# A change to a kernel

A Trainium2 kernel in Tile. Each change is traced through the code before it is run; then its result is given, and at the end why.

## The inputs

From the reference program:

~~~python
D_MODEL = 2048
BATCH = 1
SEQ = 256
DEPTH = 2
CHUNK = 64
Q_BLOCK = 128
HEAD_DIM = 128
N_HEADS = D_MODEL // HEAD_DIM
SB_HEADS = N_HEADS // 2
DIFF_HEADS = N_HEADS - SB_HEADS
SB_DIM = HEAD_DIM
DIFF_QK_DIM = HEAD_DIM // 2
DIFF_V_DIM = HEAD_DIM
ROT_DIM = DIFF_QK_DIM // 4
ROPE_THETA = 500000.0
SB_WIDTH = SB_HEADS * SB_DIM
DIFF_QK_WIDTH = DIFF_HEADS * 2 * DIFF_QK_DIM
DIFF_V_WIDTH = DIFF_HEADS * DIFF_V_DIM
MIX_WIDTH = SB_WIDTH + DIFF_V_WIDTH
IN_WIDTH = 3 * SB_WIDTH + 2 * DIFF_QK_WIDTH + DIFF_V_WIDTH
D_FF = (-(-8 * D_MODEL // 3) + 255) // 256 * 256
EPS = 1e-6
kernel_name = "stickbreak_diffattn_hybrid_encoder"
_drawn_inputs = setup_inputs
def setup_inputs(seed: int = 0) -> dict:
    key = jax.random.key(seed)
    ks = jax.random.split(key, 16)
    f32 = jnp.float32
    def nrm(k, shape, fan_in):
        return jax.random.normal(k, shape, f32) * (fan_in ** -0.5)
    def gain(k, shape):
        return 1.0 + 0.02 * jax.random.normal(k, shape, f32)
    return {
        "x": jax.random.normal(ks[0], (BATCH, SEQ, D_MODEL), f32),
        "w_in": nrm(ks[1], (DEPTH, D_MODEL, IN_WIDTH), D_MODEL),
        "w_o": nrm(ks[2], (DEPTH, MIX_WIDTH, D_MODEL), MIX_WIDTH),
        "sb_out_norm": gain(ks[3], (DEPTH, SB_HEADS, SB_DIM)),
        "diff_subln": gain(ks[4], (DEPTH, DIFF_HEADS, DIFF_V_DIM)),
        "lambda_q1": 0.1 * jax.random.normal(ks[5], (DEPTH, DIFF_QK_DIM), f32),
        "lambda_k1": 0.1 * jax.random.normal(ks[6], (DEPTH, DIFF_QK_DIM), f32),
        "lambda_q2": 0.1 * jax.random.normal(ks[7], (DEPTH, DIFF_QK_DIM), f32),
        "lambda_k2": 0.1 * jax.random.normal(ks[8], (DEPTH, DIFF_QK_DIM), f32),
        "pre_mix_norm": gain(ks[9], (DEPTH, D_MODEL)),
        "post_mix_norm": gain(ks[10], (DEPTH, D_MODEL)),
        "pre_ffn_norm": gain(ks[11], (DEPTH, D_MODEL)),
        "post_ffn_norm": gain(ks[12], (DEPTH, D_MODEL)),
        "w_gate": nrm(ks[13], (DEPTH, D_MODEL, D_FF), D_MODEL),
        "w_up": nrm(ks[14], (DEPTH, D_MODEL, D_FF), D_MODEL),
        "w_down": nrm(ks[15], (DEPTH, D_FF, D_MODEL), D_FF),
    }
def setup_inputs(seed=0):
    import zlib
    import numpy as np
    out = dict(_drawn_inputs(seed))
    spreads = {}
    factors = {'sb_out_norm': 3.381, 'diff_subln': 4.005, 'post_ffn_norm': 3.664}
    for name, (base, spread) in spreads.items():
        noise = np.random.default_rng([zlib.crc32(name.encode()), seed]).standard_normal(out[name].shape)
        drawn = base * np.exp(spread * noise) if base else spread * noise
        out[name] = __import__('jax').numpy.asarray(drawn.astype(out[name].dtype))
    for name, factor in factors.items():
        out[name] = (out[name] * factor).astype(out[name].dtype)
    return out
~~~

## The kernel

This version passes the check below. Parts that the changes do not touch are left out, as marked.

~~~python
import math
from contextlib import ExitStack, nullcontext
import concourse.bass as bass
import concourse.tile as tile
from concourse import mybir
from concourse._compat import with_exitstack
from concourse.masks import make_identity
F32 = mybir.dt.float32
F32R = mybir.dt.float32r
BF16 = mybir.dt.bfloat16
AF = mybir.ActivationFunctionType
ALU = mybir.AluOpType
AX = mybir.AxisListType
PSUM = bass.MemoryType.PSUM
P = 128
D = 2048
S = 256
L = 2
NT = S // P
KT = D // P
NH = 8
FF = 5632
CW = 512
EPS = 1e-6
NEG = -1e30
LOOKAHEAD = 4
# ... lines 27 to 32 stand in the diff
LAST_O = (3, 7)
O_SEVEN = (5, 6)
PAIRS = ((6, 8), (10, 7), (9, 0), (11, 2), (1, 3), (4, 5))
IN_SEVEN = (4, 5)
IN_ORDER = (0, 1, 4, 2, 5, 3, 6, 7)
IN_NOW = ((), IN_SEVEN, IN_SEVEN, IN_SEVEN, IN_SEVEN, ())
# ... lines 39 to 58 left out
FORESEEN_PER_LAYER = [(c, kp) for c in FORESEEN for kp in FORESEEN[c]]
# ... lines 60 to 63 left out
def weight_order():
    order = []
# ... lines 66 to 68 left out
    plan = []
    sevens, plain, own = set(), set(), set()
    for l in range(L):
# ... lines 72 to 78 left out
        order_o = [(c, kp) for kp in KP_O for c in (0, 1)]
        order_o += [(c, kp) for kp in LATE_O for c in (2, 3)] + [(c, kp) for c in (2, 3) for kp in LAST_O]
        lay["order_o"] = order_o
        for c, kp in order_o:
# ... lines 83 to 99 left out
def weights_laid_out(inputs):
    import numpy as np
    order = weight_order()[0]
    out = np.empty((len(order), P, 2 * CW), np.float32)
    for o, (name, l, kp, c) in zip(out, order):
# ... lines 105 to 132 left out
def kernel_body(
    ctx: ExitStack,
# ... lines 135 to 143 left out
    x_columns: bass.AP,
    gain_columns: bass.AP,
    weights_in_turn: bass.AP,
# ... lines 147 to 156 stand in the diff
        return ps.tile([P, CW], F32, tag="b", bufs=3, name=name)
    def last_bank(name):
        return ps.tile([P, CW], F32, tag="o", bufs=1, name=name)
    def four_banks(odd, names):
        makers = (bank, bank, bank, last_bank) if odd else (acc_bank,) * 4
        return [make(n) for make, n in zip(makers, names)]
    order, plan, sevens, plain, own = weight_order()
    stream = [weights_in_turn[i].rearrange("p (k n) -> p k n", k=2) for i in range(len(order))]
# ... lines 165 to 196 left out
        return tc.issue_after(next(load.ins for j, load in reversed(usual) if j <= i - LEAD))
    sums = {}
    foreseen, found, thirds = {}, {}, []
    def foresee(l):
        jobs = [plan[l]["up"][c, kp] for c, kp in FORESEEN_PER_LAYER]
        tiles = {}
# ... lines 203 to 210 left out
        for n, i in enumerate(jobs):
            tiles[i] = [x_pool[0].tile([P, 2, CW], F32, tag="W", bufs=2 * len(jobs), name=f"{q}{i}") for q in ("Gf", "Tf")]
# ... lines 213 to 249 left out
    def mixed_weights(i):
        g, u = raws[i - 1], raws[i]
        hi = wpool.tile([P, 2, CW], F32R, tag="hi", bufs=6, name=f"hi{i}")
        lo = wpool.tile([P, 2, CW], F32R, tag="lo", bufs=6, name=f"lo{i}")
        if i in own:
            th = wpool.tile([P, 2, CW], F32R, tag="hi", bufs=6, name=f"Th{i}")
            tl = wpool.tile([P, 2, CW], F32R, tag="lo", bufs=6, name=f"Tl{i}")
# ... lines 257 to 292 left out
            hi = wpool.tile([P, 2, CW], F32R, tag="hi", bufs=6, name=f"hi{i}")
            nc.scalar.activation(hi, raw, AF.Copy)
            lo = wpool.tile([P, 2, CW], F32R, tag="lo", bufs=6, name=f"lo{i}")
# ... lines 296 to 311 left out
    def weights(i, ahead):
        feed(i + 1 + ahead)
        return ready[i]
# ... lines 315 to 326 left out
        cols = slice(h * D // 2, (h + 1) * D // 2)
# ... lines 328 to 334 left out
    rooms = ctx.enter_context(tc.tile_pool(name="rooms", bufs=4, side="right", reuse_waits="tile"))
# ... lines 336 to 340 left out
    def new_x_pool(nm):
        if x_pool[0] is not None:
            x_pool[0].release()
        x_pool[0] = tc.alloc_tile_pool(name=nm, bufs=1, side="right", reuse_waits="tile")
        return x_pool[0]
    new_x_pool("x0")
    idle = wpool.tile([P, CW], BF16, tag="lo", bufs=6, name="idle")
# ... lines 348 to 376 left out
    def lambdas():
# ... lines 378 to 392 left out
        for l in range(L):
# ... lines 394 to 396 left out
            for q in range(2):
                col = lamsign[:, l, 2 * q + 1 : 2 * q + 2]
# ... lines 399 to 420 left out
    def transposed(t, g0, tiles, cols=range(4)):
        for cg in cols:
            pb = acc_bank(f"xT_ps{t}_{cg}")
            for j in range(4):
                k = cg * 4 + j
                nc.tensor.transpose(pb[:, j * P : (j + 1) * P], x_part(t, k * P, P), ident)
            for j in range(4):
                k = cg * 4 + j
                rounded = nc.scalar.activation(
                    tiles[k][:, 0, t * P : (t + 1) * P], pb[:, j * P : (j + 1) * P], AF.Copy, scale=gains[:, g0 + k : g0 + k + 1]
                )
            for j in range(4):
                k = cg * 4 + j
                rest = nc.vector.scalar_tensor_tensor(
                    out=tiles[k][:, 1, t * P : (t + 1) * P],
                    in0=pb[:, j * P : (j + 1) * P],
                    scalar=gains[:, g0 + k : g0 + k + 1],
                    in1=tiles[k][:, 0, t * P : (t + 1) * P].bitcast(F32),
                    op0=ALU.mult,
# ... lines 440 to 445 stand in the diff
        ss = small.tile([P, 1], F32, tag="ssx", name=f"ssx_{nm}_{t}")
        part = small.tile([P, 4], F32, tag="ssp", name=f"ssp_{nm}_{t}")
        for h in range(4):
            if parts is None:
                junk = pool.tile([P, CW], F32, tag="t2", name=f"junk_{nm}_{t}_{h}")
                nc.scalar.activation(junk, x_part(t, h * CW, CW), AF.Square, accum_out=part[:, h : h + 1])
            else:
                nc.scalar.activation(parts[h], parts[h], AF.Square, accum_out=part[:, h : h + 1])
        nc.vector.tensor_reduce(out=ss, in_=part, axis=AX.X, op=ALU.add)
# ... lines 455 to 474 left out
    def tick():
        clock[0] += 1
        for e in list(running):
            if e[0] <= clock[0]:
                try:
                    n = next(e[1])
                    e[0] = clock[0] + (PACE if n is None else n)
                except StopIteration:
                    running.remove(e)
# ... lines 484 to 501 stand in the diff
        if c % 2 == 0:
            mg[t, c // 2] = pool.tile([P, 2, CW], F32, tag="qk", bufs=4, name=f"mg_{nm}_{t}_{c}")
        m = mg[t, c // 2][:, c % 2, :]
        nc.vector.tensor_tensor(out=m, in0=acc, in1=gpost[:, c * CW : (c + 1) * CW], op=ALU.mult)
    def evac_sum(pool, acc, mg, ssm, gpost, c, t, nm, summed=False):
        m = mg[t, c // 2][:, c % 2, :]
        if summed:
            junk = pool.tile([P, CW], F32, tag="t2", name=f"jm_{nm}_{t}_{c}")
            nc.scalar.activation(junk, acc, AF.Square, accum_out=ssm[t][:, c : c + 1])
            nc.vector.tensor_tensor(out=m, in0=acc, in1=gpost[:, c * CW : (c + 1) * CW], op=ALU.mult)
            return
        nc.vector.tensor_tensor(out=m, in0=acc, in1=m, op=shared_sign(t, c % 2))
        junk = pool.tile([P, CW], F32, tag="t2", name=f"jm_{nm}_{t}_{c}")
        nc.scalar.activation(junk, m, AF.Square, accum_out=ssm[t][:, c : c + 1])
        nc.vector.tensor_tensor(out=m, in0=m, in1=gpost[:, c * CW : (c + 1) * CW], op=ALU.mult)
    def rescale(mg, ssm, t, nm, then=None, newest=None):
        halves = newest is not None
        tot = small.tile([P, 6], F32, tag="tot", name=f"tot_{nm}_{t}")
        three, most, half, ms, u, r = (tot[:, j : j + 1] for j in range(6))
        fourth = ssm[t][:, 3:4]
        nc.vector.tensor_reduce(out=three, in_=ssm[t][:, 0:3], axis=AX.X, op=ALU.add)
        nc.vector.tensor_scalar(out=most, in0=three, scalar1=1.0 / D, scalar2=EPS, op0=ALU.mult, op1=ALU.add)
        nc.vector.tensor_scalar(out=half, in0=three, scalar1=-0.5 / D, scalar2=-0.5 * EPS, op0=ALU.mult, op1=ALU.add)
        nc.scalar.activation(u, fourth, AF.Ln, scale=1.0 / D, bias=most)
        nc.scalar.activation(r, u, AF.Exp, scale=-0.5)
        nc.vector.tensor_scalar(out=ms, in0=fourth, scalar1=-0.5 / D, scalar2=half, op0=ALU.mult, op1=ALU.add)
        newton(r, u, ms)
# ... lines 529 to 535 stand in the diff
            nc.tensor.matmul(xb, turned, mg[t, 0][:, 0, :], start=False, stop=True)
        for c in range(4):
            if halves and c == 0:
                continue
            if halves and c == 3:
                for a in (0, CW // 2):
                    sl = x_part(t, c * CW + a, CW // 2)
                    nc.vector.scalar_tensor_tensor(
                        out=sl, in0=mg[t, 1][:, 1, a : a + CW // 2], scalar=r, in1=sl, op0=ALU.mult, op1=ALU.add
                    )
                    nc.sync.dma_start(ov[t][:, c * CW + a : c * CW + a + CW // 2], sl)
                continue
            sl = x_part(t, c * CW, CW)
            nc.vector.scalar_tensor_tensor(
                out=sl, in0=mg[t, c // 2][:, c % 2, :], scalar=r, in1=sl, op0=ALU.mult, op1=ALU.add
            )
            if then is not None:
                then(t, c)
        if halves:
            nc.scalar.copy(first, xb)
            nc.scalar.dma_start(ov[t][:, 0:CW], first)
    def store(t, c):
        cols = slice(c * CW, (c + 1) * CW)
        nc.sync.dma_start(ov[t][:, cols], x_part(t, c * CW, CW))
    def norm_pair(pool, ob, mix, mixed, h0, gcol, nm):
# ... lines 561 to 576 left out
        if nm[0] == "d":
            both = early_room([P, 2, 2, S], f"mix_{nm}", F32R)
        for j in range(2):
            mix[h0 + j] = both[:, j] if nm[0] == "d" else pool.tile([P, 2, S], F32R, tag="mixs", bufs=NH, name=f"mix_{nm}_{j}")
# ... lines 581 to 596 left out
    def attend(pool, kind, l, g, st, mix, mixed):
        for hp in range(2):
# ... lines 599 to 604 left out
            for j in range(2):
                cols = slice((2 * hp + j) * P, (2 * hp + j + 1) * P)
# ... lines 607 to 614 left out
            g0 = (64 if kind == "sb" else 80) + l * NH + h0
# ... lines 616 to 672 left out
    def diff_weights(pool, l, g, st, j):
        q, k = st["q"], st["k"]
        for hp in range(2):
# ... lines 676 to 737 left out
            if hp not in st["pT"]:
                st["pT"][hp] = pool.tile([P, 2 * (S + P)], F32, tag="w", bufs=3, name=f"pT_{l}_{g}_{hp}")
            w = st["pT"][hp]
# ... lines 741 to 743 left out
            st["w"][hp, j] = tuple(wj[:, b * P : (b + 1) * P] for b in range(3))
        st["scored"] += 1
    def rotate(pool, tok, t, nm):
# ... lines 747 to 750 left out
            return rope_sb[:, t, a:b].unsqueeze(1).to_broadcast([P, NH, b - a])
        eng = nc.gpsimd
        eng.tensor_tensor(out=ra, in0=v16, in1=table(0, 16), op=ALU.mult)
# ... lines 754 to 759 stand in the diff
            kp = len(xr)
            xr.append(pool.tile([P, 2, S], F32, tag="tok", name=f"xr{kp}"))
            nc.sync.dma_start(xr[kp], x_columns[:, 2 * kp : 2 * kp + 2, :])
        opened = []
        def split(k):
            g, src = gains[:, k : k + 1], xr[k // 2][:, k % 2, :]
            if k == 0:
                with tc.high_priority(offset=URGENT):
                    opened.append(nc.vector.tensor_scalar(out=xT[k][:, 0, :], in0=src, scalar1=g, scalar2=None, op0=ALU.mult))
            else:
                nc.scalar.activation(xT[k][:, 0, :], src, AF.Copy, scale=g)
            nc.vector.scalar_tensor_tensor(
                out=xT[k][:, 1, :], in0=src, scalar=g, in1=xT[k][:, 0, :].bitcast(F32), op0=ALU.mult, op1=ALU.subtract
# ... lines 773 to 777 left out
        both = []
# ... lines 779 to 781 left out
                wpool.tile([P, 2, CW], F32R, tag="hi", bufs=6, name=f"hi{i}"),
                wpool.tile([P, 2, CW], F32R, tag="lo", bufs=6, name=f"lo{i}"),
            ))
            raws.append(both[i][0])
        for kk in range(2):
# ... lines 787 to 790 left out
        for kk in range(2):
            split(kk)
            for raw, hi, lo in both:
                nc.scalar.activation(hi[:, kk, :], raw[:, kk, :], AF.Copy)
                with tc.issue_after(opened[0].ins):
                    nc.vector.tensor_tensor(out=lo[:, kk, :], in0=raw[:, kk, :], in1=hi[:, kk, :].bitcast(F32), op=ALU.subtract)
        for i in range(2):
            ready[i] = both[i][1:]
        fed[0] = 2
        for kp in range(KT // 2):
            if kp:
                split(2 * kp)
                split(2 * kp + 1)
# ... lines 804 to 811 stand in the diff
                next(stats)
            if kp >= 4 and kp - 4 < len(IN_SEVEN):
                sums_of(IN_SEVEN[kp - 4])
    def first_stats(pool, rs):
        parts = []
        for t in range(NT):
            for h in range(0, 4, 2):
                both = early_room([P, 2, CW], f"x0_{t}_{h}")
                for j in (h, h + 1):
                    parts.append(both[:, j - h, :])
                    nc.sync.dma_start(parts[-1], xv[t][:, j * CW : (j + 1) * CW])
                if t == 1 and h == 2:
                    late_constants(pool)
                    rs += [inv_rms(u, pool, "in0", parts[4 * u : 4 * u + 4]) for u in range(NT)]
                    scales(rs)
                yield
    def scales(rs):
        for t in range(NT):
# ... lines 830 to 843 stand in the diff
            st = tiles[2 * kp + kk]
            nc.vector.tensor_tensor(out=f[:, kk, :], in0=st[:, 0, :].bitcast(F32), in1=st[:, 1, :].bitcast(F32), op=ALU.add)
        return token_sums(pool, spool, bufs, f[:, 0, 0:P], f[:, 1, 0:P], f[:, 0, P:S], f[:, 1, P:S], f"{nm}_{kp}", **kw)
    def mixer_in(pool, l, rs, xT, mix, mixed):
# ... lines 848 to 850 left out
        def sums_of(kp):
            forms[kp] = pair_forms(pool, pool.sums, len(IN_SEVEN), xT, kp, f"in{l}")
        for n, cc in enumerate(PAIRS):
            banks = four_banks(n == 0, [f"in{l}_{c}_{t}" for t in range(NT) for c in cc])
            mine = IN_NOW[n]
            w, toks = None, {}
            def settle(t):
                with tc.high_priority(offset=URGENT):
                    for col, c in enumerate(cc):
# ... lines 860 to 864 left out
                        st = heads.setdefault((kind // 3, g), {"w": {}, "pT": {}, "scored": 0})
                        if kind in (2, 5):
                            if t == 0:
                                st["half"] = pool.tile([P, NT, CW], F32, tag="v", bufs=2, name=f"v{l}_{c}")
# ... lines 869 to 878 left out
            def flip(c, toks):
                kind, g = divmod(c, 2)
                st = heads[kind // 3, g]
                before = {(0, 0): (1, 0), (0, 1): (1, 1)}.get((kind // 3, g))
# ... lines 883 to 895 left out
                if "qdone" in st and "kdone" in st:
                    if kind < 3:
                        start(stick_weights(pool, l, g, st))
                        start(attend(pool, "sb", l, g, st, mix, mixed))
                    else:
                        for j in range(2):
                            start(diff_weights(pool, l, g, st, j), 1 + 3 * j)
                        start(attend(pool, "df", l, g, st, mix, mixed))
            if n == 0 and l == 0:
                opening(pool, banks, xT, first_stats(pool, rs), sums_of, settle)
                start(lambdas())
            else:
                kps = IN_ORDER if n else tuple(range(KT // 2))
                extra = None
# ... lines 910 to 916 stand in the diff
                    if kp in mine:
                        if extra is None:
                            assert math.inf not in taken
                            extra = four_banks(True, [f"{q}_in{l}_{n}" for q in ("p1", "p6", "p7", "q5")])
                        seven_in(banks, extra, forms[kp], xT, l, cc, kp, kp == mine[0], kp == mine[-1])
                        if kp == mine[-1]:
                            burst[:] = None, clock[0] + SETTLE
                            w = pool.tile([P, 4, CW], F32, tag="gpost", bufs=1, name=f"w{l}_{n}")
                            with tc.high_priority(offset=URGENT):
                                shared_part(extra, [w[:, i, :] for i in range(4)])
                            if n + 1 < len(PAIRS) and IN_NOW[n + 1]:
                                burst[0] = clock[0] + 4 * (len(kps) - 1 - j) + 4 * IN_ORDER.index(IN_NOW[n + 1][0])
                            else:
# ... lines 930 to 940 stand in the diff
                            eight_in(banks, xT, l, cc, kp, (t,), first, last)
                            if last:
                                settle(t)
                    else:
                        eight_in(banks, xT, l, cc, kp, range(NT), first, last)
                    if j == 0 and n == len(PAIRS) - 1:
                        xs[:] = [[late_room([P, D // 2], f"x{l}_{t}_{h}") for h in range(2)] for t in range(NT)]
# ... lines 948 to 951 left out
            for c in cc:
                if c // 2 not in (2, 5):
                    start(flip(c, toks), wait if c // 2 < 3 else wait + 18)
                    wait += 3
    def seven_in(banks, extra, sums, xT, l, cc, kp, first, last):
        hi, lo = weights(plan[l]["in"][cc[0], kp], LOOKAHEAD)
        m = weights(plan[l]["in"][cc[1], kp], LOOKAHEAD)
        seven_products(banks, extra, sums, *pair_blocks(xT, kp), hi, lo, m, first, last)
    def pair_blocks(tiles, kp):
        e, o = tiles[2 * kp], tiles[2 * kp + 1]
        return (e[:, 0, 0:P], e[:, 1, 0:P]), (o[:, 0, 0:P], o[:, 1, 0:P]), (o[:, 0, P:S], o[:, 1, P:S])
    def load_gain(pool, v, nm, gp=None):
        if gp is None:
            gp = pool.tile([P, D], F32, tag="gpost", bufs=1, name=f"gpost_{nm}")
# ... lines 966 to 978 stand in the diff
        nc.vector.tensor_tensor(out=s[:, 1, :], in0=s[:, 0, :], in1=a11, op=ALU.subtract)
        nc.vector.tensor_tensor(out=s[:, 2, :], in0=a11, in1=a21, op=ALU.subtract)
        nc.vector.tensor_tensor(out=s[:, 3, :], in0=a12, in1=s[:, 1, :], op=ALU.subtract)
        if spool is None:
            both = late_room([P, 2, 4, P], f"ss{nm}", F32R)
            sh, sl = both[:, 0], both[:, 1]
        else:
            sh = spool.tile([P, 4, P], F32R, tag=tags[0], bufs=bufs, name=f"sh{nm}")
            sl = spool.tile([P, 4, P], F32R, tag=tags[1], bufs=bufs, name=f"sl{nm}")
        nc.scalar.activation(sh, s, AF.Copy)
        nc.vector.tensor_tensor(out=sl, in0=s, in1=sh.bitcast(F32), op=ALU.subtract)
        return [(sh[:, j, :], sl[:, j, :]) for j in range(4)]
    def seven_products(banks, extra, sums, a11, a12, a22, hi, lo, m, first, last):
# ... lines 992 to 1013 left out
    def shared_sign(t, col):
        return ALU.subtract if (t, col) == (1, 0) else ALU.add
    xT = None
    for l in range(L):
        pool = Rooms(tc, f"att{l}")
        if l == 0:
            xT = x_tiles("xT0")
# ... lines 1021 to 1023 left out
        mix, mixed = {}, set()
        mixer_in(pool, l, rs, xT, mix, mixed)
        new_x_pool(f"ahead{l}")
        start(foresee(l), AHEAD_AT)
# ... lines 1028 to 1043 stand in the diff
        open_sums[0] = True
# ... lines 1045 to 1052 stand in the diff
            hi, lo = weights(i, LOOKAHEAD)
            m = weights(j, LOOKAHEAD)
            seven_products(got, extra, forms[kp], *pair_blocks(mix, kp), hi, lo, m, kp == O_SEVEN[0], kp == O_SEVEN[-1])
            if kp == O_SEVEN[-1]:
                for t in range(NT):
                    mg[t, 1] = pool.tile([P, 2, CW], F32, tag="qk", bufs=4, name=f"mg_o{l}_{t}_1")
                shared_part(extra, [mg[t, 1][:, h, :] for t in range(NT) for h in range(2)])
                for c in (2, 3):
                    nc.vector.tensor_tensor(out=accs[c, 1], in0=accs[c, 1], in1=mg[1, 1][:, c - 2, :], op=shared_sign(1, c - 2))
        assert all(plan[l]["up"][at] in foreseen for at in FORESEEN_PER_LAYER)
        new_x_pool(f"xF{l}")
# ... lines 1064 to 1086 stand in the diff
        pool = tc.alloc_tile_pool(name=f"ffn{l}", bufs=5, reuse_waits="tile")
        gu = tc.alloc_tile_pool(name=f"gu{l}", bufs=1, reuse_waits="tile")
        mix_pool[0] = gu
        for tag, bufs, shape in (("sh", len(SEVEN), [P, 4, P]), ("sl", len(SEVEN), [P, 4, P]), ("G", 3, [P, 2, CW]), ("T", 4, [P, 2, CW])):
            gu.tile(shape, F32, tag=tag, bufs=bufs, name=f"place_{tag}{l}")
        mix_raw[:] = gu, 3, 4, plan[l]["down"][0, 0]
        act = []
        forms = {}
        def pair_sums(kp):
            f = pool.tile([P, 2, S], F32, tag="t2", name=f"f{l}_{kp}")
            for kk in range(2):
# ... lines 1098 to 1112 stand in the diff
            e, o = xT[2 * kp], xT[2 * kp + 1]
            a11, a12, a22 = (e[:, 0, 0:P], e[:, 1, 0:P]), (o[:, 0, 0:P], o[:, 1, 0:P]), (o[:, 0, P:S], o[:, 1, P:S])
            seven_products(banks, extra, forms[kp], a11, a12, a22, hi, lo, m, first, last)
        for c in range(FF // CW):
            banks = four_banks(1 - c % 2, [f"c{q}_{l}_{c}" for q in ("11", "12", "21", "22")])
# ... lines 1118 to 1136 stand in the diff
                seven(banks, extra, c, kp, kp == mine[0], kp == mine[-1])
                if kp == mine[-1]:
                    w = [pool.tile([P, CW], F32, tag="t2", name=f"w{j}_{l}_{c}") for j in range(4)]
                    held[:] = shared_part(extra, w), 2
            if c < 4:
                at = early_room([P, 4, S], f"act{l}_{c}")
            elif c < FF // CW - 4:
                at = pool.tile([P, 4, S], F32, tag="act", bufs=FF // CW - 8, name=f"act{l}_{c}")
            else:
                at = late_room([P, 4, S], f"act{l}_{c}")
            act.append(at)
            sg = [w[0], w[2]]
            for t, u in ((0, w[1]), (1, w[3])):
                nc.vector.tensor_tensor(out=sg[t], in0=banks[2 * t], in1=sg[t], op=shared_sign(t, 0))
# ... lines 1151 to 1163 left out
        dn = tc.alloc_tile_pool(name=f"dn{l}", bufs=4, reuse_waits="tile")
        mix_raw[:] = dn, 3, 3, plan[l]["down"][3, FF // P // 2 - 1] + 1
        exp_ln_tables()
        gpost = load_gain(dn, post_ffn_norm[l], f"ffn{l}")
        mg = {}
        ssm = [small.tile([P, 4], F32, tag="ssm", name=f"ssm_d{l}_{t}") for t in range(NT)]
        nkp = FF // P // 2
        for half in range(2):
            split, forms = {}, {}
            mine = DOWN_SEVEN[half]
            def prep(kp):
                if kp in split or kp >= nkp:
                    return
                src = act[kp // 2][:, 2 * (kp % 2) : 2 * (kp % 2) + 2, :]
                jh = dn.tile([P, 2, S], F32R, tag="jh", bufs=4, name=f"jh{l}_{half}_{kp}")
                nc.scalar.activation(jh, src, AF.Copy)
                jl = dn.tile([P, 2, S], F32R, tag="jl", bufs=4, name=f"jl{l}_{half}_{kp}")
                nc.vector.tensor_tensor(out=jl, in0=src, in1=jh.bitcast(F32), op=ALU.subtract)
                split[kp] = (jh, jl)
                if kp in mine:
                    a11, a12, a21, a22 = src[:, 0, 0:P], src[:, 1, 0:P], src[:, 0, P:S], src[:, 1, P:S]
                    forms[kp] = token_sums(pool, mix_pool[0], 2, a11, a12, a21, a22, f"{l}_{half}_{kp}")
# ... lines 1186 to 1207 stand in the diff
                jh, jl = split[kp]
                a11, a12, a22 = ((jh[:, kk, cols], jl[:, kk, cols]) for kk, cols in ((0, slice(0, P)), (1, slice(0, P)), (1, slice(P, S))))
                hi, lo = weights(plan[l]["down"][cc[0], kp], LOOKAHEAD)
                m = weights(plan[l]["down"][cc[1], kp], LOOKAHEAD)
                seven_products(got, extra, forms[kp], a11, a12, a22, hi, lo, m, kp == mine[0], kp == mine[-1])
            tail = TAIL if half == 1 else 0
            open_sums[0] = half == 1 and l + 1 == L
            for kp in range(nkp - tail):
# ... lines 1216 to 1222 left out
                if kp not in mine:
                    down(kp, range(NT))
                    continue
# ... lines 1226 to 1228 left out
                if kp == mine[-1]:
                    for t in range(NT):
                        mg[t, half] = dn.tile([P, 2, CW], F32, tag="qk", bufs=4, name=f"mg_d{l}_{t}_{half}")
                    held[:] = shared_part(extra, [mg[t, half][:, j, :] for t in range(NT) for j in range(2)]), 2
                    if open_sums[0]:
                        for c in cc:
                            nc.vector.tensor_tensor(out=accs[c, 1], in0=accs[c, 1], in1=mg[1, half][:, c % 2, :], op=shared_sign(1, c % 2))
            if half == 1:
                xT = None
# ... lines 1238 to 1264 stand in the diff
            x_pool[0].release()
        dn.release()
        pool.release()
# ... lines 1268 to 1271 left out
_OUTS = [((1, 256, 2048), "float32")]
def _columns(inputs):
    import numpy as np
    x = np.asarray(inputs["x"]).reshape(S, KT, P).transpose(2, 1, 0)
# ... lines 1276 to 1283 left out
def kernel(**inputs):
# ... lines 1285 to 1303 left out
    got = tuple(r.results[0][f"out_{i}_dram"] for i in range(len(_OUTS)))
    return got[0]
~~~

## The check

Each version is built for the chip and then run in the instruction-level simulator with its race detector on. The run must end, and the outputs must be finite and agree with the reference within bounds. A version can fail by a data race, a semaphore race, a deadlock, NaN or inf, wrong values, a read of memory that it has not written, or a refusal by the build. The simulator fills memory that was never written with NaN and refuses most reads of bytes that still belong to an earlier tile. Tile gives a tile its slot at its first write; tiles of one tag take their slots in the order in which the code first writes them, while other ready work may be reordered; a deadlock over slots is found when the kernel is built.

## Change 1, to the kernel above

~~~diff
--- before.py
+++ after.py
@@ -27,6 +27,7 @@
 PACE = 2
 DEFER_ACT = 7
 URGENT = 50
+FIRST = 250
 TAIL = 3
 KP_O = (4, 5, 6, 7, 0, 1, 2, 3)
 LATE_O = (4, 5, 0, 1, 6, 2)
@@ -147,10 +148,45 @@
     out: bass.AP,
 ):
     nc = tc.nc
+    ctx.enter_context(tc.manual_schedule(engines={mybir.EngineType.PE}))
     const = ctx.enter_context(tc.tile_pool(name="const", bufs=1))
     small = ctx.enter_context(tc.tile_pool(name="small", bufs=4))
     wpool = ctx.enter_context(tc.tile_pool(name="wpool", bufs=1))
     ps = ctx.enter_context(tc.tile_pool(name="ps", bufs=1, space=PSUM))
+    open_sums = [False]
+    def mm(out, stat, moving, start, stop):
+        return nc.tensor.matmul(out, stat, moving, start=start, stop=stop, skip_group_check=open_sums[0])
+    def product(a, stat, moving, first, last):
+        sh, sl = stat
+        hi, lo = moving
+        mm(a, sl, hi, first, False)
+        mm(a, sh, hi, False, False)
+        return mm(a, sh, lo, False, last)
+    def two_products(banks, stat, ws, kk, first, last, rest_first=True):
+        sh, sl = stat
+        his, los = ([w[j][:, kk, :] for w in ws] for j in range(2))
+        jobs = [(sl, his)], [(sh, his), (sh, los)]
+        jobs = jobs[0] + jobs[1] if rest_first else jobs[1] + jobs[0]
+        for n, (st, moving) in enumerate(jobs):
+            for a, w in zip(banks, moving):
+                mm(a, st, w, first and n == 0, last and n == 2)
+    def pair_of(tiles, kp):
+        def stat(kk, t):
+            st = tiles[2 * kp + kk]
+            return st[:, 0, t * P : (t + 1) * P], st[:, 1, t * P : (t + 1) * P]
+        return stat
+    def eight(banks, ws, stat, toks, first, last):
+        for kk in range(2):
+            for t in toks:
+                tick()
+                two_products(banks[2 * t : 2 * t + 2], stat(kk, t), ws, kk, first and kk == 0, last and kk == 1)
+    def first_three(banks, ws, stats, column, before):
+        sixes = [(t, j, kk) for t in range(NT) for j in range(3) for kk in range(2)]
+        for n, (t, j, kk) in enumerate(sixes):
+            for at in before.get(n, ()):
+                column(*at)
+            tick()
+            two_products(banks[2 * t : 2 * t + 2], stats[j](kk, t), ws[j], kk, (j, kk) == (0, 0), False)
     def acc_bank(name):
         return ps.tile([P, CW], F32, tag="acc", bufs=4, name=name)
     def bank(name):
@@ -440,6 +476,11 @@
                     op1=ALU.subtract,
                 )
         return rounded, rest
+    def column_of(g0, tiles):
+        def column(t, cg):
+            with tc.high_priority(offset=FIRST):
+                transposed(t, g0, tiles, cols=(cg,))
+        return column
     def x_tiles(nm):
         return [x_pool[0].tile([P, 2, S], F32R, tag="xT", bufs=KT, name=f"{nm}_{k}") for k in range(KT)]
     def inv_rms(t, pool, nm, parts=None):
@@ -484,18 +525,10 @@
     def run_until(done):
         while not done():
             tick()
-    def unit(accs, stat, i, kp, toks, first, last, ahead=LOOKAHEAD):
-        hi, lo = weights(i, ahead)
-        for kk in range(2):
-            tick()
-            k = 2 * kp + kk
-            for t in toks:
-                st = stat[k]
-                sh, sl = st[:, 0, t * P : (t + 1) * P], st[:, 1, t * P : (t + 1) * P]
-                a = accs[t]
-                nc.tensor.matmul(a, sh, hi[:, kk, :], start=first and kk == 0, stop=False, skip_group_check=open_sums[0])
-                nc.tensor.matmul(a, sh, lo[:, kk, :], start=False, stop=False, skip_group_check=open_sums[0])
-                nc.tensor.matmul(a, sl, hi[:, kk, :], start=False, stop=last and kk == 1, skip_group_check=open_sums[0])
+    def unit(acc, stat, i, kp, t, last, kks=range(2)):
+        hi, lo = weights(i, 0)
+        for kk in kks:
+            product(acc, pair_of(stat, kp)(kk, t), (hi[:, kk, :], lo[:, kk, :]), False, last and kk == 1)
     def evac_chunk(pool, acc, mg, ssm, gpost, c, t, nm):
         junk = pool.tile([P, CW], F32, tag="t2", name=f"jm_{nm}_{t}_{c}")
         nc.scalar.activation(junk, acc, AF.Square, accum_out=ssm[t][:, c : c + 1])
@@ -529,7 +562,7 @@
         if halves:
             xb = acc_bank(f"xb_{nm}")
             first = x_part(t, 0, CW)
-            with tc.issue_after(newest[0].ins):
+            with tc.issue_after(newest.ins):
                 nc.tensor.matmul(xb, ident, first, start=True, stop=False)
             turned = pool.tile([P, P], F32, tag="t2", name=f"r_{nm}")
             nc.scalar.activation(turned, ident, AF.Copy, scale=r)
@@ -754,6 +787,23 @@
         eng.tensor_tensor(out=rb[:, :, 0:8], in0=v16[:, :, 8:16], in1=table(16, 24), op=ALU.mult)
         eng.tensor_tensor(out=rb[:, :, 8:16], in0=v16[:, :, 0:8], in1=table(24, 32), op=ALU.mult)
         eng.tensor_tensor(out=v16, in0=ra, in1=rb, op=ALU.add)
+    def first_pair(accs, xT, both):
+        tick()
+        tick()
+        stat = pair_of(xT, 0)
+        hi, lo = ([b[j][:, 0, :] for b in both] for j in (1, 2))
+        for t, col in ((0, 0), (0, 1), (1, 0), (1, 1)):
+            mm(accs[2 * t + col], stat(0, t)[0], hi[col], True, False)
+        for col in range(2):
+            mm(accs[col], stat(0, 0)[0], lo[col], False, False)
+            mm(accs[col], stat(0, 0)[1], hi[col], False, False)
+            mm(accs[2 + col], stat(0, 1)[1], hi[col], False, False)
+            mm(accs[2 + col], stat(0, 1)[0], lo[col], False, False)
+        tick()
+        tick()
+        ws = [b[1:] for b in both]
+        for t in range(NT):
+            two_products(accs[2 * t : 2 * t + 2], stat(1, t), ws, 1, False, False)
     def opening(pool, accs, xT, stats, sums_of, settle):
         xr = []
         def load():
@@ -804,8 +854,11 @@
             if kp + 2 < KT // 2:
                 load()
                 fetch(2 * kp + 6)
+            if kp == 0:
+                first_pair(accs, xT, both)
+                continue
             for part in ((0,), (1,)) if kp == KT // 2 - 1 else (range(NT),):
-                eight_in(accs, xT, 0, PAIRS[0], kp, part, kp == 0, kp == KT // 2 - 1, 0)
+                eight_in(accs, xT, 0, PAIRS[0], kp, part, False, kp == KT // 2 - 1, 0)
                 if kp == KT // 2 - 1:
                     settle(part[0])
             if 3 <= kp < 7:
@@ -830,14 +883,7 @@
             nc.vector.tensor_scalar_mul(rs[t][:, 1:2], rs[t][:, 0:1], 1.0 / math.sqrt(P))
             nc.vector.tensor_scalar_mul(rs[t][:, 2:3], rs[t][:, 0:1], 1.0 / 8.0)
     def eight_in(accs, xT, l, cc, kp, toks, first, last, ahead=LOOKAHEAD):
-        ws = [weights(plan[l]["in"][c, kp], ahead) for c in cc]
-        for kk in range(2):
-            for t in toks:
-                tick()
-                st = xT[2 * kp + kk]
-                stat = (st[:, 0, t * P : (t + 1) * P], st[:, 1, t * P : (t + 1) * P])
-                for col, (hi, lo) in enumerate(ws):
-                    product(accs[2 * t + col], stat, (hi[:, kk, :], lo[:, kk, :]), first and kk == 0, last and kk == 1)
+        eight(accs, [weights(plan[l]["in"][c, kp], ahead) for c in cc], pair_of(xT, kp), toks, first, last)
     def pair_forms(pool, spool, bufs, tiles, kp, nm, **kw):
         f = pool.tile([P, 2, S], F32, tag="t2", name=f"f{nm}_{kp}")
         for kk in range(2):
@@ -910,7 +956,7 @@
                 burst[0] = clock[0] + 4 * kps.index(mine[0]) if mine and n else None
                 for j, kp in enumerate(kps):
                     first, last = j == 0, j == len(kps) - 1
-                    if n == 0 and 2 <= j < 2 + len(IN_SEVEN):
+                    if n == 0 and 3 <= j < 2 + len(IN_SEVEN):
                         sums_of(IN_SEVEN[j - 2])
                     if n == 0 and 3 <= j < 7:
                         put_away(f"in{l}", j - 3)
@@ -930,11 +976,16 @@
                                 pool.end_of_sums()
                                 mix_pool[0] = pool
                         continue
-                    if n == 0 and j < 2:
-                        if j == 0:
-                            for t in range(NT):
-                                for kp in kps[:2]:
-                                    eight_in(banks, xT, l, cc, kp, (t,), kp == kps[0], False)
+                    if n == 0 and j < 3:
+                        if j == 2:
+                            first_three(
+                                banks,
+                                [[weights(plan[l]["in"][c, k], LOOKAHEAD) for c in cc] for k in kps[:3]],
+                                [pair_of(xT, k) for k in kps[:3]],
+                                column_of(l * KT, xT),
+                                {3: ((0, 2),), 5: ((0, 3),), 6: ((1, 0), (1, 1)), 8: ((1, 2),), 9: ((1, 3),)},
+                            )
+                            sums_of(IN_SEVEN[0])
                         continue
                     if first or last:
                         for t in range(NT):
@@ -966,13 +1017,6 @@
         with in_turn():
             nc.sync.dma_start(gp, v.partition_broadcast(P))
         return gp
-    open_sums = [False]
-    def product(a, stat, moving, first, last):
-        sh, sl = stat
-        hi, lo = moving
-        nc.tensor.matmul(a, sh, hi, start=first, stop=False, skip_group_check=open_sums[0])
-        nc.tensor.matmul(a, sh, lo, start=False, stop=False, skip_group_check=open_sums[0])
-        nc.tensor.matmul(a, sl, hi, start=False, stop=last, skip_group_check=open_sums[0])
     def token_sums(pool, spool, bufs, a11, a12, a21, a22, nm, tags=("sh", "sl")):
         s = pool.tile([P, 4, P], F32, tag="t2", name=f"s{nm}")
         nc.vector.tensor_tensor(out=s[:, 0, :], in0=a21, in1=a22, op=ALU.add)
@@ -1028,16 +1072,18 @@
         gpost = load_gain(pool, post_mix_norm[l], f"mix{l}")
         mg = {}
         ssm = [small.tile([P, 4], F32, tag="ssm", name=f"ssm_o{l}_{t}") for t in range(NT)]
-        accs = {(c, t): acc_bank(f"o{l}_{c}_{t}") for c in (0, 1) for t in range(NT)}
+        got = [acc_bank(f"o{l}_{c}_{t}") for t in range(NT) for c in (0, 1)]
         forms = {}
-        for n, (c, kp) in enumerate(plan[l]["order_o"][:16]):
+        for n, kp in enumerate(KP_O):
             run_until(lambda: mixed >= {2 * kp, 2 * kp + 1})
-            unit({t: accs[c, t] for t in range(NT)}, mix, plan[l]["o"][c, kp], kp, range(NT), kp == KP_O[0], kp == KP_O[-1])
-            if kp == KP_O[-1]:
-                for t in range(NT):
-                    evac_chunk(pool, accs[c, t], mg, ssm, gpost, c, t, f"o{l}")
-            if n in (9, 11):
-                kp = O_SEVEN[(n - 9) // 2]
+            ws = [weights(plan[l]["o"][c, kp], LOOKAHEAD) for c in (0, 1)]
+            for toks in ((0,), (1,)) if kp == KP_O[-1] else (range(NT),):
+                eight(got, ws, pair_of(mix, kp), toks, kp == KP_O[0], kp == KP_O[-1])
+                if kp == KP_O[-1]:
+                    for c in (0, 1):
+                        evac_chunk(pool, got[2 * toks[0] + c], mg, ssm, gpost, c, toks[0], f"o{l}")
+            if n in (4, 5):
+                kp = O_SEVEN[n - 4]
                 forms[kp] = pair_forms(pool, pool, 4, mix, kp, f"o{l}", tags=("tok", "tok"))
         got = four_banks(True, [f"o{l}_{c}_{t}" for t in range(NT) for c in (2, 3)])
         accs = {(c, t): got[2 * t + c - 2] for c in (2, 3) for t in range(NT)}
@@ -1045,8 +1091,8 @@
         for kp in LATE_O:
             i, j = (plan[l]["o"][c, kp] for c in (2, 3))
             if kp not in O_SEVEN:
-                for c, i in ((2, i), (3, j)):
-                    unit({t: accs[c, t] for t in range(NT)}, mix, i, kp, range(NT), kp == LATE_O[0], False)
+                ws = [weights(i, LOOKAHEAD), weights(j, LOOKAHEAD)]
+                eight(got, ws, pair_of(mix, kp), (0,) if kp == LATE_O[-1] else range(NT), kp == LATE_O[0], False)
                 continue
             if kp == O_SEVEN[0]:
                 extra = four_banks(False, [f"{q}_o{l}" for q in ("p1", "p6", "p7", "q5")])
@@ -1064,23 +1110,33 @@
         xT = x_tiles(f"xF{l}")
         idx = plan[l]["o"][2, LAST_O[0]]
         last_o = [(c, kp) for c in (2, 3) for kp in LAST_O]
+        def last_unit(n, t, kks=range(2)):
+            c, kp = last_o[n]
+            unit(accs[c, t], mix, idx + n, kp, t, kp == LAST_O[-1], kks)
+        last_unit(0, 0)
+        eight(got, ws, pair_of(mix, LATE_O[-1]), (1,), False, False)
         with tc.manual_schedule(engines={mybir.EngineType.Activation, mybir.EngineType.DVE}):
             feed(idx + 6)
             for n, (c, kp) in enumerate(last_o):
-                unit({0: accs[c, 0]}, mix, idx + n, kp, (0,), False, kp == LAST_O[-1], 0)
+                if n:
+                    last_unit(n, 0)
                 if kp == LAST_O[-1]:
                     evac_sum(pool, accs[c, 0], mg, ssm, gpost, c, 0, f"o{l}")
             rescale(mg, ssm, 0, f"o{l}")
+            for n in range(3):
+                last_unit(n, 1)
+            last_unit(3, 1, (0,))
             for n, (c, kp) in enumerate(last_o):
                 feed(idx + 7 + n)
                 fetch(min(idx + 12 + n, idx + 12))
-                unit({1: accs[c, 1]}, mix, idx + n, kp, (1,), False, kp == LAST_O[-1], 0)
                 transposed(0, 32 + l * KT, xT, cols=(n,))
-                if (c, kp) == (2, LAST_O[-1]):
+                if n == 1:
                     evac_sum(pool, accs[2, 1], mg, ssm, gpost, 2, 1, f"o{l}", True)
+                if n == 2:
+                    last_unit(3, 1, (1,))
         with tc.high_priority(offset=URGENT):
             evac_sum(pool, accs[3, 1], mg, ssm, gpost, 3, 1, f"o{l}", True)
-            rescale(mg, ssm, 1, f"o{l}", lambda t, c: transposed(t, 32 + l * KT, xT, cols=(c,)))
+            rescale(mg, ssm, 1, f"o{l}")
         open_sums[0] = False
         rs = [inv_rms(t, pool, f"ffn{l}") for t in range(NT)]
         pool.release()
@@ -1098,15 +1154,8 @@
                 st = xT[2 * kp + kk]
                 nc.vector.tensor_tensor(out=f[:, kk, :], in0=st[:, 0, :].bitcast(F32), in1=st[:, 1, :].bitcast(F32), op=ALU.add)
             forms[kp] = token_sums(pool, gu if kp in SEVEN else None, len(SEVEN), f[:, 0, 0:P], f[:, 1, 0:P], f[:, 0, P:S], f[:, 1, P:S], f"{l}_{kp}")
-        def eight(banks, c, kp, toks, first, last):
-            g, u = weights(plan[l]["gate"][c, kp], LOOKAHEAD), weights(plan[l]["up"][c, kp], LOOKAHEAD)
-            for kk in range(2):
-                st = xT[2 * kp + kk]
-                for t in toks:
-                    tick()
-                    stat = (st[:, 0, t * P : (t + 1) * P], st[:, 1, t * P : (t + 1) * P])
-                    for col, (hi, lo) in enumerate((g, u)):
-                        product(banks[2 * t + col], stat, (hi[:, kk, :], lo[:, kk, :]), first and kk == 0, last and kk == 1)
+        def both(c, kp):
+            return [weights(plan[l][name][c, kp], LOOKAHEAD) for name in ("gate", "up")]
         def seven(banks, extra, c, kp, first, last):
             hi, lo = weights(plan[l]["gate"][c, kp], LOOKAHEAD)
             m = weights(plan[l]["up"][c, kp], LOOKAHEAD)
@@ -1118,19 +1167,23 @@
             mine = gate_sevens(c)
             order = FIRST_ORDER if c == 0 else tuple(range(KT // 2))
             if c == 0:
-                for t in range(NT):
-                    for kp in order[:2]:
-                        eight(banks, c, kp, (t,), kp == order[0], False)
-                order = order[2:]
+                first_three(
+                    banks,
+                    [both(c, kp) for kp in order[:3]],
+                    [pair_of(xT, kp) for kp in order[:3]],
+                    column_of(32 + l * KT, xT),
+                    {6: ((1, 0), (1, 1)), 8: ((1, 2),), 9: ((1, 3),)},
+                )
+                order = order[3:]
             extra = None
-            for n, kp in enumerate(order):
+            for n, kp in enumerate(order, KT // 2 - 2 - len(order) if c == 0 else 0):
                 if n == 1 and c in AWAY_AT:
                     put_away(f"ffn{l}", AWAY_AT.index(c))
                 if (c, n) in FORM_AT:
                     with after_rests():
                         pair_sums(FORM_AT[c, n])
                 if kp not in mine:
-                    eight(banks, c, kp, range(NT), kp == 0, kp == order[-1])
+                    eight(banks, both(c, kp), pair_of(xT, kp), range(NT), kp == 0, kp == order[-1])
                     continue
                 if kp == mine[0]:
                     extra = four_banks(c % 2, [f"{q}_{l}_{c}" for q in ("p1", "p6", "p7", "q5")])
@@ -1186,22 +1239,14 @@
             cc = (2 * half, 2 * half + 1)
             got = four_banks(half, [f"dn{l}_{c}_{t}" for t in range(NT) for c in cc])
             accs = {(c, t): got[2 * t + c % 2] for c in cc for t in range(NT)}
+            def halves(kp):
+                jh, jl = split[kp]
+                return lambda kk, t: (jh[:, kk, t * P : (t + 1) * P], jl[:, kk, t * P : (t + 1) * P])
             def down(kp, toks):
                 for n in range(3):
                     prep(kp + n)
-                jh, jl = split[kp]
                 ws = [weights(plan[l]["down"][c, kp], LOOKAHEAD) for c in cc]
-                for kk in range(2):
-                    tick()
-                    tick()
-                    first, last = kp == 0 and kk == 0, kp == nkp - 1 and kk == 1
-                    for t in toks:
-                        sh, sl = jh[:, kk, t * P : (t + 1) * P], jl[:, kk, t * P : (t + 1) * P]
-                        for c, (hi, lo) in zip(cc, ws):
-                            nc.tensor.matmul(accs[c, t], sh, hi[:, kk, :], start=first, stop=False, skip_group_check=open_sums[0])
-                            nc.tensor.matmul(accs[c, t], sh, lo[:, kk, :], start=False, stop=False, skip_group_check=open_sums[0])
-                        for c, (hi, lo) in zip(cc, ws):
-                            nc.tensor.matmul(accs[c, t], sl, hi[:, kk, :], start=False, stop=last, skip_group_check=open_sums[0])
+                eight(got, ws, halves(kp), toks, kp == 0, kp == nkp - 1)
             def down_seven(kp):
                 for n in range(3):
                     prep(kp + n)
@@ -1238,27 +1283,41 @@
                 if l + 1 < L:
                     new_x_pool(f"x{l + 1}")
                     xT = x_tiles(f"xI{l}")
-            for t in range(NT):
-                if not tail:
+            if not tail:
+                for t in range(NT):
                     for c in cc:
                         evac_sum(pool, accs[c, t], mg, ssm, gpost, c, t, f"d{l}")
-                    continue
+                continue
+            def column_sums(c, t, kp, kks=range(2)):
+                hi, lo = weights(plan[l]["down"][c, kp], LOOKAHEAD)
+                for kk in kks:
+                    newest = product(accs[c, t], halves(kp)(kk, t), (hi[:, kk, :], lo[:, kk, :]), False, kp == nkp - 1 and kk == 1)
+                return newest
+            column = None if xT is None else column_of((l + 1) * KT, xT)
+            for kp in range(nkp - tail, nkp):
+                tick()
+                tick()
+                prep(kp)
+                if kp < nkp - 1:
+                    ws = [weights(plan[l]["down"][c, kp], LOOKAHEAD) for c in cc]
+                    eight(got, ws, halves(kp), (0,), False, False)
+            for t in range(NT):
                 for c in cc:
-                    for kp in range(nkp - tail, nkp):
-                        tick()
-                        prep(kp)
-                        jh, jl = split[kp]
-                        hi, lo = weights(plan[l]["down"][c, kp], LOOKAHEAD)
-                        for kk in range(2):
-                            sh, sl = jh[:, kk, t * P : (t + 1) * P], jl[:, kk, t * P : (t + 1) * P]
-                            last = kp == nkp - 1 and kk == 1
-                            nc.tensor.matmul(accs[c, t], sh, hi[:, kk, :], start=False, stop=False, skip_group_check=open_sums[0])
-                            nc.tensor.matmul(accs[c, t], sh, lo[:, kk, :], start=False, stop=False, skip_group_check=open_sums[0])
-                            newest = [nc.tensor.matmul(accs[c, t], sl, hi[:, kk, :], start=False, stop=last, skip_group_check=open_sums[0])]
+                    for kp in range(nkp - 1 if t == 0 else nkp - tail, nkp):
+                        if column is None or (t, c) != (1, cc[1]) or kp == nkp - tail:
+                            newest = column_sums(c, t, kp)
+                            continue
+                        newest = column_sums(c, t, kp, (0,))
+                        if kp == nkp - 2:
+                            column(0, 0)
+                        newest = column_sums(c, t, kp, (1,))
+                        if kp == nkp - 2:
+                            column(0, 1)
                     with tc.high_priority(offset=URGENT):
                         evac_sum(pool, accs[c, t], mg, ssm, gpost, c, t, f"d{l}", open_sums[0] and t == 1)
                 with tc.high_priority(offset=URGENT):
-                    rescale(mg, ssm, t, f"d{l}", store if xT is None else lambda t, c: transposed(t, (l + 1) * KT, xT, cols=(c,)), newest if open_sums[0] and t == 1 else None)
+                    ending = open_sums[0] and t == 1
+                    rescale(mg, ssm, t, f"d{l}", store if xT is None else None, newest if ending else None)
         if l + 1 < L:
             rs = [inv_rms(t, pool, f"in{l + 1}") for t in range(NT)]
         if l + 1 == L:
~~~

### Trace

1. The hunks in order.
- `FIRST = 250`, a new priority offset.
- `manual_schedule(engines={PE})` over the whole kernel; new helpers `mm`, `two_products`, `pair_of`, `first_three`, and `product` and `eight` moved up and rewritten.
- `column_of` wraps `transposed` (tag "acc", 4 banks).
- `unit` works on one token half.
- `rescale` takes `newest` bare.
- `first_pair` and `opening`: pair 0, four banks.
- `eight_in` and the `mixer_in` start: three pairs first, transposes interleaved.
- The output projection: `got` lists, `eight`, `last_unit`.
- The FFN start: `first_three`, then `order[3:]`.
- `down`, and the tail loop with `column_sums`.

2. PE in program order. Does a PE instruction need a slot that only a later PE instruction frees? Dependencies run backwards in the trace, so only slots can close a cycle, among them those of "acc" 4, "b" 3, "o" 1, "hi" and "lo" 6 each. ACT and DVE remain reorderable outside the inner block. Each place is counted below.

3. Arithmetic of `two_products`. `jobs` flattens to (sl, his), (sh, his), (sh, los), so n runs 0..2. `first and n == 0` starts each of the two banks once; `last and n == 2` stops each once. By the Trainium skill, a start clears the written bits of the 2 KiB bank in the quadrants touched. Each accumulator is a [P, 512] F32 tile, one whole bank, so no start disturbs a neighbour. The same three terms are summed as before.

4. `first_pair`. Four starts with sh·hi on banks 0, 1, 2, 3. For col 0, bank 0 gets sh·lo and sl·hi, bank 2 gets sl·hi and sh·lo; col 1 does banks 1 and 3. Then kk=1 with start False. Three terms per bank per kk. `both[i]` is (raw, hi, lo), so `b[j]` with j 1 and 2 is right and `b[1:]` is a (hi, lo) pair. Both kk were written by the loop `for kk in range(2): split(kk)`. Later pairs pass first=False, so nothing restarts. The `continue` skips only branches for kp of 3 or more.

5. `first_three` for l=1. `sixes` has 12 entries: n 0..5 is t=0, n 6..11 is t=1. Pairs 0, 1, 2 use k 0..5, which columns 0 and 1 (k 0..7) write. For t=0 those two columns come from the layer-0 tail; for t=1, `6: ((1, 0), (1, 1))` runs before n=6. Columns 2 and 3 come at 3, 5, 8, 9: all eight once. `sums_of(IN_SEVEN[0])` needs k 8 and 9, column 2, and follows; j=3 asks `IN_SEVEN[1]`. `put_away` starts at j=3, after the last transpose. No unwritten xT is read.

6. Slots there. Banks are `four_banks(True)`: three "b" and one "o"; transposes take "acc", disjoint. Weights: three pairs of two are 6 hi and 6 lo, exactly 6 slots. With LOOKAHEAD, up to four further hi tiles are traced before the PE reads. Do they block? They are ACT and DVE writes that wait for a slot; the PE needs those tiles only after `first_three`, and ACT may still do the transposes' evacuations. No cycle.

7. Output projection, first half. `got[2 * t + c]` matches the list order t outer, c inner. KP_O's last is 3; it runs t=0, evacuates c 0 and 1, then t=1. `evac_chunk` allocates mg at c=0 and fills the other half at c=1. `n in (4, 5)` gives O_SEVEN[0], O_SEVEN[1]; the old 9 and 11 were the second units of positions 4 and 5. Same point.

8. Second half. Does the `ws` used after the loop belong to kp=2? LATE_O ends with 2, which is not in O_SEVEN, so yes. t=0 runs in the loop, `last_unit(0, 0)` follows, then t=1. Six weights are live (two of kp 2, idx..idx+3). The DVE add into accs[c,1] comes before the t=1 products through the same tile; `open_sums` skips the group check. By the Trainium skill, engine writes leave the bits alone, so accumulation continues onto the corrected value.

9. The inner manual block on ACT and DVE. `feed(idx + 6)` needs the slots of kp 2, already read by earlier PE instructions. Units (n, 1) for n 0..2 and half of 3 precede the loop. `feed(idx + 7)` needs slot idx, read by then; `feed(idx + 10)` at n=3 needs idx+3, whose second half is issued at n=2. The sum for c=2 at n=1 follows units 0 and 1. Unit 3's two halves accumulate with the stop on kk=1. No wait points forward. idx+4..idx+9 are then the six weights of the FFN start.

10. FFN start. Token 0's four columns were made in step 9; token 1's come at 6, 8, 9. `order[3:]` has 5 entries if FIRST_ORDER has 8, and the enumerate start is 8-2-5 = 1, which keeps the old numbering. A FORM_AT key (0, 0) would be lost; FORM_AT and FIRST_ORDER are left out, and no printed line shows such a key.

11. Ticks. The pairs of LATE_O that are not in O_SEVEN now give 4+4+4+2 = 14 against 16 before `assert all(plan...foreseen)`. Whether `foresee` has slack depends on left-out lines.

12. Tail of down. nkp=22, tail 3: kp 19, 20 for t=0 through `eight`, then 21 by column; t=1 runs 19..21 per column. Each (c, t, kp) is added once and stopped at kp 21, kk=1. Six weights are live, three jh and jl of four. Columns (0,0) and (0,1) enter at kp 20 of c=3, after `rescale` of t=0; banks "acc" against got's "b" and "o". In the last layer `column` is None, `newest` is the final matmul, and `rescale` uses `newest.ins`; the xb matmuls follow in PE order.

13. Weighing. The riskiest new access is the t=1 products in `first_three`, reading xT that is transposed inside the same loop; `6: ((1, 0), (1, 1))` closes it. The exact fit of six hi slots under a fixed PE order is closed by steps 6, 9 and 12. What remains lies in left-out constants and the tick budget. The forecast is that the version passes.

Verdict before the run: it passes the check (chance of passing: 77 in 100).

### Result

The version passed the check. It also gave the right result on a Trainium2 chip.

## Why change 1 passed

A near version read memory that it had not written, or went out of bounds:

~~~text
RuntimeError: Attempt to read data for sbuf tensor xI0_8_9787 (id: 1837) accessed memory that's potentially conflicting with
  - Th385_9657 (line 296, id: 1809)
~~~

From that version to this one:

~~~diff
--- before.py
+++ after.py
@@ -957,5 +957,5 @@
                 for j, kp in enumerate(kps):
                     first, last = j == 0, j == len(kps) - 1
-                    if n == 0 and 2 <= j < 2 + len(IN_SEVEN):
+                    if n == 0 and 3 <= j < 2 + len(IN_SEVEN):
                         sums_of(IN_SEVEN[j - 2])
                     if n == 0 and 3 <= j < 7:
@@ -986,4 +986,5 @@
                                 {3: ((0, 2),), 5: ((0, 3),), 6: ((1, 0), (1, 1)), 8: ((1, 2),), 9: ((1, 3),)},
                             )
+                            sums_of(IN_SEVEN[0])
                         continue
                     if first or last:
~~~

The place where the near version broke is the layer-1 start, where six of the eight xT columns are transposed inside `first_three`. `sums_of(IN_SEVEN[0])` means pair 4, so `pair_forms` reads `tiles[2 * kp + kk]`, tiles 8 and 9, over all 256 tokens. Column 2 (k 8 to 11) writes these, by `3: ((0, 2),)` for token half 0 and `8: ((1, 2),)` for half 1.

In the near version the guard `2 <= j` asks for those sums on the trip j = 2, above the `first_three` call of that same trip, so the read of xT[8] is traced before any write. The message names just that tile, `xI0_8_9787` (from `x_tiles(f"xI{l}")` with l = 0), in conflict with bytes of another tile, `Th385_9657`. The rule is the check's, as the statement and message give it: most reads of bytes that still hold another tile's data are refused, and this one was.

The passing version has `3 <= j` and calls `sums_of(IN_SEVEN[0])` after `first_three`, when all columns are traced. At j = 3 `IN_SEVEN[1]`, pair 5 (tiles 10 and 11), also finds column 2 written. Tile tracks read-after-write in traced order, so later reordering of ready work cannot undo this.

The trace in hindsight. The forecast was right. Step 5 decided it: the sums need "k 8 and 9, column 2, and follows", exactly the order that the near version broke. Step 13 ranks another access, the t=1 products, as riskiest; the near run shows that the sums were the one that did break.

False: step 4, the `continue` "skips only branches for kp of 3 or more". It also skips the `for part` loop with `eight_in` at kp 0, which `first_pair` replaces.

Steps 9, 10 and 11 rested on left-out lines: the weights after idx+3, `FORM_AT` and `FIRST_ORDER`, and the tick slack of `foresee`. The pass settles these for this version only; that the six-slot fit under a fixed PE order does not deadlock is settled too.

To carry over. When a change moves the writes of tiles into a later helper call, list every reader of those tiles in the same loop trip, side computations such as `sums_of` included, and check that each is traced after the writes of what it reads.
